# A change to a kernel

A Trainium2 kernel in raw Bass. Each change is traced through the code before it is run; then its result is given, and at the end why.

## The inputs

From the reference program:

~~~python
D_MODEL = 1024
BATCH = 1
SEQ = 256
DEPTH = 2
GRID_W = 64
CTX_LEN = 256
N_MIXERS = 2
HEAD_SIZE = 64
N_HEADS = D_MODEL // HEAD_SIZE
DECAY_LORA = 64
ICLR_LORA = 64
VRES_LORA = 32
GATE_LORA = 128
GN_EPS = 64e-5
N_DIR = 2
CHUNK = 128
SG_GROUPS = 16
SG_FFN = 4 * D_MODEL
SG_HALF = SG_FFN // 2
N_EXPERTS = 16
N_EXPERT_GROUPS = 4
TOP_K = 2
EXPERT_FFN = 512
N_MOD = 6
NORM_EPS = 1e-6
LN_EPS = 1e-5
kernel_name = "hybrid_rwkv7_chunksgu_groupmoe_prefix"
~~~

The reference program's inputs, by name, type and shape:

~~~text
x: float32 [1, 256, 1024]
c: float32 [1, 1024]
ctx: float32 [1, 256, 1024]
c_ctx: float32 [1024]
w_mod: float32 [2, 1024, 6144]
b_mod: float32 [2, 6144]
norm1_g: float32 [2, 1024]
norm2_g: float32 [2, 1024]
rw_mu: float32 [1, 6, 1024]
rw_wr: float32 [1, 1024, 1024]
rw_wk: float32 [1, 1024, 1024]
rw_wv: float32 [1, 1024, 1024]
rw_wo: float32 [1, 1024, 1024]
rw_w0: float32 [1, 2, 1024]
rw_w1: float32 [1, 2, 1024, 64]
rw_w2: float32 [1, 2, 64, 1024]
rw_a0: float32 [1, 2, 1024]
rw_a1: float32 [1, 2, 1024, 64]
rw_a2: float32 [1, 2, 64, 1024]
rw_v0: float32 [0, 1024]
rw_v1: float32 [0, 1024, 32]
rw_v2: float32 [0, 32, 1024]
rw_g1: float32 [1, 1024, 128]
rw_g2: float32 [1, 128, 1024]
rw_kk: float32 [1, 1024]
rw_ka: float32 [1, 1024]
rw_rk: float32 [1, 16, 64]
rw_lnx_g: float32 [1, 1024]
rw_lnx_b: float32 [1, 1024]
sg_w_in: float32 [1, 1024, 4096]
sg_b_in: float32 [1, 4096]
sg_ln_g: float32 [1, 2048]
sg_ln_b: float32 [1, 2048]
sg_w_s: float32 [1, 16, 128, 128]
sg_b_s: float32 [1, 16, 128]
sg_w_out: float32 [1, 2048, 1024]
w_router: float32 [1024, 16]
router_bias: float32 [16]
ex_w_gate: float32 [2, 16, 1024, 512]
ex_w_up: float32 [2, 16, 1024, 512]
ex_w_down: float32 [2, 16, 512, 1024]
final_g: float32 [1024]
~~~

## The kernel

This version passes the check below. Parts that the changes do not touch are left out, as marked.

~~~python
import concourse.bass as bass
from concourse import mybir
from contextlib import ExitStack
from math import exp
F32 = mybir.dt.float32
ACT = mybir.ActivationFunctionType
ALU = mybir.AluOpType
AX = mybir.AxisListType
P = 128
D = 1024
KT = D // P
T = 256
NT = T // P
HEADS, HS = 16, 64
# ... lines 15 to 17 left out
HALF = 2048
VG = HALF // P
# ... lines 20 to 22 left out
UNIT = 4096
RING = 6
DECAY = exp(-0.5)
LEVELS = [2, 4, 8, 16, 32, 64]
def bc(ap, dim, shape):
    return ap.unsqueeze(dim).broadcast_to(shape)
def build(nc, A, out):
    ctx = ExitStack()
    with ctx:
        def sem(name):
            return ctx.enter_context(nc.semaphore(name))
        ARENA = 53184
        arena = ctx.enter_context(nc.sbuf_tensor("arena", [P, ARENA], F32))
        psum = ctx.enter_context(nc.psum_tensor("psum", [P, 8 * 512], F32))
        def bank(i):
            return psum[:, 512 * i:512 * i + 512]
        class Place:
            def __init__(self, at):
                self.at = at
            def __call__(self, *dims):
# ... lines 43 to 45 left out
                ap = arena[:, self.at:self.at + n]
                self.at += n
                assert self.at <= ARENA, self.at
# ... lines 49 to 51 left out
                    ap = ap.rearrange("p (a b c) -> p a b c", b=dims[1], c=dims[2])
                return ap
        keep = Place(0)
        ident = keep(P)
        ones = keep(P)
# ... lines 57 to 63 stand in the diff
        before = keep(P)
        iota = keep(P)
        wr = keep(KT, EXPERTS)
        rbias = keep(EXPERTS)
        route = keep(512)
        plan = keep(2, 9).bitcast(mybir.dt.int32)
        KEEP_END = keep.at
        c_cols, ctx_cols = cols[:, 0, 0:8], cols[:, 0, 8:16]
# ... lines 72 to 75 left out
        kk_cols, ka_cols, rk_cols = cols[:, 0, 80:88], cols[:, 0, 88:96], cols[:, 0, 96:104]
# ... lines 77 to 79 left out
        RING_AT = KEEP_END
        ring = [arena[:, RING_AT + UNIT * s:RING_AT + UNIT * (s + 1)] for s in range(RING)]
        rw = Place(KEEP_END)
        kT = rw(KT, 2 * T)
        kkT = rw(KT, 2 * T)
        hones = rw(P)
# ... lines 86 to 90 left out
        tanw = rw(2 * T)
        loa = rw(2 * T)
        sigg = rw(T)
        lora2 = rw(3, D)
        omka = rw(KT)
        rksel = rw(KT, 2)
        smid, send = rw(KT), rw(KT)
        lmid, lend = rw(KT), rw(KT)
        bonus = rw(NT, HEADS)
# ... lines 100 to 105 stand in the diff
        xx = pj(KT, 2 * T)
        xj = [pj(KT, 2 * T), pj(KT, 2 * T)]
        slots2 = [pj(UNIT), pj(UNIT)]
# ... lines 109 to 116 stand in the diff
        buf1, buf2 = ck(HEADS, P), ck(HEADS, P)
        X, XT, T1 = ck(HEADS, P), ck(HEADS, P), ck(HEADS, P)
        sig, icl, D0, D1, E2 = ck(KT, P), ck(KT, P), ck(KT, P), ck(KT, P), ck(KT, P)
        W, U, S = ck(D), ck(D), ck(KT, P)
        yo = Place(TEMP_AT)
# ... lines 122 to 124 left out
        mx = Place(RING_AT + RING * UNIT)
# ... lines 126 to 128 left out
        gm = Place(mx.at)
# ... lines 130 to 137 left out
        ye = mx(D)
        uT = gm(VG, T)
        vtok = gm(NT, HALF)
        wsT = mx(VG, P)
        brow = mx(3, HALF)
        bsrow = mx(VG * P)
# ... lines 144 to 161 stand in the diff
        pr_mm, pr_ev = sem("pairs_done"), sem("pairs_masked")
        w1_mm, w1_ev = sem("w1_done"), sem("w1_ready")
        y1_mm, y1_ev = sem("y1_done"), sem("y1_added")
        xt2_r, tp_mm, tp_ev = sem("xt2_ready"), sem("x_transpose"), sem("xt_ready")
        t1_mm, t1_ev, x_mm, x_ev = map(sem, ("merge_nx", "merge_nx_masked", "merge_xnx", "merge_x_ready"))
        w_mm, w_ev, u_mm, u_ev, y_mm, y_ev, s_mm, s_ev, s_mid = map(sem, (
            "w_state_done", "w_ready", "u_done", "u_ready", "y_done", "y_added", "state_done", "state_next", "state_mid"))
        wo_in, ln_in = sem("wo_in"), sem("lnx_in")
        g_mm, g_ev, var_r, sd_r, y_r, y_T, yg_r, o_mm, x_r = map(sem, (
            "gate_done", "gate_ready", "var_ready", "sd_ready", "y_normed", "y_transposed", "yg_ready", "mixer_out_done", "x_mixed"))
        lg_mm, sc_r, m_r, rank_mm, ht_mm, ht_r, plan_r, moe_x = map(sem, (
            "logits_done", "scores_ready", "choice_ready", "ranks_done", "h_tok_transposed", "h_tok_ready",
            "plan_ready", "x_after_moe"))
        class Pass:
            def __init__(self, name):
                (self.picked, self.turned, self.given, self.gathered, self.staged, self.gate, self.up, self.silu,
                 self.hidden, self.hidden_turned, self.hidden_ready, self.down, self.out, self.scattered) = (
                    sem(f"{name}_{x}") for x in (
# ... lines 180 to 182 left out
        more_in = [sem(f"moe{l}_more_weights") for l in range(2)]
        gm_in = sem("gmlp_rows_in")
        u_pj, u_gl, v_pj, v_add, v_gl, v_ln0, v_sd, v_ln, ws_tr, ws_ev, sp_mm, sp_ev, go_mm = map(sem, (
            "u_proj", "u_gelu", "v_proj", "v_biased", "v_gelu", "v_var", "v_sd", "v_normed", "ws_transposed", "ws_ready",
            "spatial_done", "spatial_gated", "gmlp_out"))
        f_T, f_ev, stored = sem("out_transposed"), sem("out_ready"), sem("out_stored")
        CONSTS = [0]
        U_MOD0, U_EX0, U_MOD1 = 0, 12, 60
        U_WIN, U_WS, U_WOUT, U_EX1 = 72, 80, 81, 85
        U_EX = [U_EX0, U_EX1]
        def landed(eng, n):
            eng.wait_ge(loaded[n % RING], 16 * (n // RING + 1))
# ... lines 195 to 202 left out
            eng.wait_ge(plan_r, 2 * (l + 1))
            return eng.value_load(plan[0:1, l, 0:1], min_val=0, max_val=MORE)
        block = ctx.enter_context(nc.Block())
        @block.sync
        def _(sp):
# ... lines 208 to 222 stand in the diff
                             A[w][0].rearrange("(k p) (h f) -> h p k f", p=P, f=512)[h]).then_inc(pslot[n % 2], 16)
                if n == 1:
                    sp.wait_ge(mod_done, 12)
                    for i, w in enumerate(("rw_w1", "rw_a1")):
                        for d in range(2):
                            sp.dma_start(lora1[:, i, :, 64 * d:64 * d + 64],
                                         A[w][0, d].rearrange("(k p) c -> p k c", p=P)).then_inc(lora1_in, 16)
                    sp.dma_start(lora1[:, 2, :, :], A["rw_g1"][0].rearrange("(k p) c -> p k c", p=P))\
                      .then_inc(lora1_in, 16)
                    for i, w in enumerate(("rw_w2", "rw_a2")):
                        for d in range(2):
                            sp.dma_start(lora2[64 * d:64 * d + 64, i, :], A[w][0, d]).then_inc(lora2_in, 16)
                    sp.dma_start(lora2[:, 2, :], A["rw_g2"][0]).then_inc(lora2_in, 16)
            sp.wait_ge(til_r, 8)
            for h in range(2):
                sp.dma_start(wo[h].rearrange("p (k f) -> p k f", f=512),
                             A["rw_wo"][0].rearrange("(k p) (h f) -> h p k f", p=P, f=512)[h]).then_inc(wo_in, 16)
            sp.wait_ge(y_ev, 4)
            sp.dma_start(lng, A["rw_lnx_g"][0].partition_broadcast(P)).then_inc(ln_in, 16)
            sp.dma_start(lnb, A["rw_lnx_b"][0].partition_broadcast(P)).then_inc(ln_in, 16)
            def experts(l):
                src = [A["ex_w_gate"][l].rearrange("(i e) (k p) f -> i e p k f", p=P, e=2),
                       A["ex_w_up"][l].rearrange("(i e) (k p) f -> i e p k f", p=P, e=2),
                       A["ex_w_down"][l].rearrange("(i e) (k p) f -> i e p k f", p=P, e=2)]
                used = (moe_s[l].gate, moe_s[l].up, moe_s[l].down)
                def fetch(j, e, i, done):
                    s = ring[(U_EX[l] + 2 * j + e) % RING]
                    sp.dma_start(s.rearrange("p (k f) -> p k f", f=src[j].shape[-1]), src[j][i, e]).then_inc(done, 16)
                for j in range(3):
                    for e in range(2):
                        n = U_EX[l] + 2 * j + e
                        if l == 1:
                            sp.wait_ge(*freed[n - RING])
                        fetch(j, e, 0, loaded[n % RING])
                with sp.Fori(1, PAIRS) as i:
                    for j in range(3):
                        sp.wait_ge(used[j], i)
                        for e in range(2):
                            fetch(j, e, i, loaded[(U_EX[l] + 2 * j + e) % RING])
# ... lines 262 to 278 left out
            for u in range(12):
                freed[U_MOD1 + u] = (mod_done, 12 + u + 1)
# ... lines 281 to 287 left out
            for u in range(12):
                if u < RING:
                    sp.wait_ge(freed[U_MOD1 + u - RING], n_more + PAIRS)
                else:
                    sp.wait_ge(*freed[U_MOD1 + u - RING])
                unit(U_MOD1 + u, A["w_mod"][1].rearrange("(k p) (u f) -> u p k f", p=P, f=512)[u])
            sp.dma_start(brow[:, 0, :], A["sg_b_in"][0, HALF:2 * HALF].partition_broadcast(P)).then_inc(gm_in, 16)
            sp.dma_start(brow[:, 1, :], A["sg_ln_g"][0].partition_broadcast(P)).then_inc(gm_in, 16)
            sp.dma_start(brow[:, 2, :], A["sg_ln_b"][0].partition_broadcast(P)).then_inc(gm_in, 16)
            sp.dma_start(bsrow[0:1, :], A["sg_b_s"][0].rearrange("(a g) i -> a (g i)", a=1)).then_inc(gm_in, 16)
            for u in range(8):
                sp.wait_ge(*freed[U_WIN + u - RING])
                unit(U_WIN + u, A["sg_w_in"][0].rearrange("(k p) (u f) -> u p k f", p=P, f=512)[u])
            sp.wait_ge(*freed[U_WS - RING])
            s = U_WS % RING
            sp.dma_start(ring[s][:, 0:VG * P].rearrange("p (g j) -> p g j", j=P),
                         A["sg_w_s"][0].rearrange("g i j -> i g j")).then_inc(loaded[s], 16)
            for u in range(4):
                sp.wait_ge(*freed[U_WOUT + u - RING])
                unit(U_WOUT + u, A["sg_w_out"][0].rearrange("(u k p) f -> u p k f", p=P, k=4)[u])
            experts(1)
            sp.wait_ge(f_ev, 2)
            sp.dma_start(out[0].rearrange("(t p) d -> p t d", p=P), tok_out).then_inc(stored, 16)
# ... lines 311 to 327 stand in the diff
            def make(ins):
                made[0] += 1
                ins.then_inc(cst, 1)
                pool.wait_ge(cst, made[0])
            make(pool.memset(ident, 0.0))
            make(pool.memset(ones, 1.0))
            for i, v in enumerate((1e-6, 64e-5, 1e-5)):
# ... lines 335 to 340 left out
            make(pool.affine_select(out=ident, in_=ident, compare_op=ALU.not_equal, fill=1.0, base=0,
# ... lines 342 to 344 left out
            CONSTS[0] = made[0]
            pool.wait_ge(mod_done, 12)
            make(pool.memset(hones, 0.0))
# ... lines 348 to 350 left out
            make(pool.memset(rksel, 0.0))
            for h in range(2):
                make(pool.memset(hones[64 * h:64 * h + 64, 64 * h:64 * h + 64], 1.0))
            for d, (step, cm) in enumerate(((1, -1), (-1, 1))):
# ... lines 355 to 359 left out
            for d in range(2):
                for i, m in enumerate([1] + LEVELS):
# ... lines 362 to 368 left out
                                        pattern=[[-2 * m, P // (2 * m)], [0, m]], channel_multiplier=1))
            for d, m, v in views:
                first = m if d == 0 else 0
                make(pool.affine_select(out=v, in_=v, compare_op=ALU.is_ge, fill=0.0, base=first + m - 1,
                                        pattern=[[2 * m, P // (2 * m)], [0, m]], channel_multiplier=-1))
# ... lines 374 to 402 stand in the diff
                    hf, t = (q - 8) // 4, (q - 8) % 4
                    ins = act.copy(V[:, t, 512 * hf:512 * hf + 512], src)
                elif q < 24:
                    ins = act.copy(rT[:, q - 16, :], src[:, 0:T])
                elif q == 24:
                    ins = act.activation(tanw, src, ACT.Tanh)
                elif q == 25:
                    ins = act.copy(loa, src)
# ... lines 411 to 418 stand in the diff
                for m in range(8):
                    act.wait_ge(z_mm, 4 * n + m // 4 + 1)
                    if m == 0 and n > 0:
                        act.wait_ge(bk_tok, 4 * handed_before(n))
# ... lines 423 to 430 left out
                act.activation(smid, lmid, ACT.Exp, scale=-DECAY).then_inc(e_r, 1)
                act.activation(send, lend, ACT.Exp, scale=-DECAY).then_inc(e_r, 1)
                act.wait_ge(d0_r, n + 1)
                act.activation(E2, D1, ACT.Exp, scale=DECAY).then_inc(e_r, 1)
                act.activation(D0, D0, ACT.Exp, scale=-DECAY).then_inc(e_r, 1)
                act.wait_ge(e_r, 5 * n + 3)
                act.activation(D1, D1, ACT.Exp, scale=-DECAY).then_inc(e_r, 1)
                if not last:
                    for j, dst in enumerate((Btok, Btok, Ktok, Ktok)):
                        act.wait_ge(bk_T, 4 * handed_before(n) + j + 1)
                        act.copy(dst[:, 512 * (j % 2):512 * (j % 2) + 512], bank(4 + j)).then_inc(bk_tok, 1)
                act.wait_ge(w1_mm, 2 * n + 2)
                act.copy(W, psum[:, 0:1024]).then_inc(w1_ev, 1)
                for i in range(6):
                    for g in range(4):
                        act.wait_ge(tp_mm, 24 * n + 4 * i + g + 1)
                        dst = X if i == 0 else XT
                        act.copy(dst[:, 4 * g:4 * g + 4, :], bank(2 * g).rearrange("p (a b) -> p a b", b=P)).then_inc(tp_ev, 1)
                act.wait_ge(u_mm, 2 * n + 2)
                act.copy(U, psum[:, 1024:2048]).then_inc(u_ev, 1)
            act.wait_ge(g_mm, 4)
            act.copy(gT, psum[:, 2048:4096].rearrange("p (k t) -> p k t", t=T)).then_inc(g_ev, 1)
            act.wait_ge(var_r, 1)
            act.activation(yr, yv, ACT.Sqrt).then_inc(sd_r, 1)
            def router(l):
                act.wait_ge(lg_mm, l + 1)
                act.activation(route[:, 0:32], bank(1)[:, 0:32], ACT.Sigmoid).then_inc(sc_r, 1)
                for b in range(4):
                    act.wait_ge(ht_mm, 4 * l + b + 1)
                    act.copy(h2tok[:, b // 2, 512 * (b % 2):512 * (b % 2) + 512], bank(4 + b)).then_inc(ht_r, 1)
            def pair(Q, q):
                act.wait_ge(Q.gathered, q + 1)
                act.copy(xs, psum[:, 2048:3072].rearrange("p (k t) -> p k t", t=P)).then_inc(Q.staged, 1)
                act.wait_ge(Q.gate, q + 1)
                act.activation(sg, bank(4), ACT.Silu).then_inc(Q.silu, 1)
                act.wait_ge(Q.hidden_turned, q + 1)
                act.copy(heT, bank(6).rearrange("p (k t) -> p k t", t=P)).then_inc(Q.hidden_ready, 1)
            def moe(l):
                Q = moe_s[l]
                for b in range(4):
                    act.wait_ge(Q.turned, b + 1)
                    act.copy(giveT[:, 2 * b:2 * b + 2, :], bank(4 + b).rearrange("p (a t) -> p a t", t=T)).then_inc(Q.given, 1)
# ... lines 473 to 475 left out
                with act.Fori(0, MORE) as i:
                    with act.If(n_more > i):
                        act.wait_ge(Q.turned, i + 5)
                        act.copy(giveT[:, 0, :], bank(4)[:, 0:T]).then_inc(Q.given, 1)
                        pair(Q, i + PAIRS)
            act.wait_ge(x_r, 1)
# ... lines 482 to 487 stand in the diff
                act.wait_ge(u_pj, m // 2 * 2 + 2)
                act.activation(uT[:, m, :], bank(m // 2)[:, T * (m % 2):T * (m % 2) + T], ACT.Gelu,
                               bias=bu_cols[:, m:m + 1]).then_inc(u_gl, 1)
            for q in range(8):
# ... lines 492 to 494 left out
            for b in range(4):
                act.wait_ge(ws_tr, b + 1)
                act.copy(wsT[:, 4 * b:4 * b + 4, :], bank(b).rearrange("p (a j) -> p a j", j=P)).then_inc(ws_ev, 1)
            act.wait_ge(v_ln0, 2)
            act.activation(rstd, mv[:, :, 1], ACT.Sqrt, bias=epsc[:, 2:3]).then_inc(v_sd, 1)
            act.wait_ge(x_r, 2)
            norm(4, xT, sq, rs)
# ... lines 502 to 504 left out
            norm(5, xT, sq, rs)
            for t in range(2):
                act.wait_ge(f_T, 2 * t + 2)
                act.copy(tok_out[:, t, :], psum[:, 1024 + 1024 * t:2048 + 1024 * t]).then_inc(f_ev, 1)
        @block.vector
        def _(dve):
            steps = [0]
            def link(ins):
                steps[0] += 1
                ins.then_inc(dst, 1)
                dve.wait_ge(dst, steps[0])
            def send_step(ins):
# ... lines 517 to 523 stand in the diff
                m = modc[:, l, :, :]
                todo = [(0, m[:, 8:16, 1], n1_cols[0]), (1, m[:, 8:16, 0], n1_cols[0]), (2, m[:, 32:40, 0], n2_cols[0])] if l == 0 \
                    else [(3, m[:, 8:16, 0], n1_cols[1]), (4, m[:, 32:40, 0], n2_cols[1])]
                for i, sc, g in todo:
# ... lines 528 to 537 stand in the diff
                    else:
                        ins = dve.tensor_scalar(dest[:, k, :], dest[:, k, :], scale[:, k:k + 1], shift[:, k:k + 1], ALU.mult, ALU.add)
                    if k < KT - 1:
# ... lines 541 to 549 stand in the diff
                                       (Hh, KT, slice(0, T - 1), slice(1, T), slice(T - 1, T))):
                send_step(dve.tensor_tensor(xx[:, a:b, to], H[:, a:b, fr], H[:, a:b, to], ALU.subtract))
                send_step(dve.tensor_scalar(xx[:, a:b, edge], H[:, a:b, edge], -1.0, None, ALU.mult))
            for qd in range(4):
                for k in range(2 * qd, 2 * qd + 2):
                    hl, xl = H[:, k, T:2 * T], xx[:, k, T:2 * T]
                    if qd < 2:
                        g = lambda v: v.rearrange("p (r c) -> p r c", c=GRID_W)
                        to, fr = (slice(1, GRID_W), slice(0, GRID_W - 1))[::1 if qd == 0 else -1]
                        edge = slice(0, 1) if qd == 0 else slice(GRID_W - 1, GRID_W)
                        send_step(dve.tensor_tensor(g(xl)[:, :, to], g(hl)[:, :, fr], g(hl)[:, :, to], ALU.subtract))
                        send_step(dve.tensor_scalar(g(xl)[:, :, edge], g(hl)[:, :, edge], -1.0, None, ALU.mult))
                    else:
                        to, fr = (slice(GRID_W, T), slice(0, T - GRID_W))[::1 if qd == 2 else -1]
                        edge = slice(0, GRID_W) if qd == 2 else slice(T - GRID_W, T)
# ... lines 565 to 572 stand in the diff
                for k in range(KT):
# ... lines 574 to 597 stand in the diff
                tok = slice(P * c, P * c + P)
                dve.wait_ge(z_sig, 16 * n + 16)
                rev = slice(None, None, -1) if d else slice(None)
                for m in range(KT):
                    send_step(dve.tensor_tensor_scan(D1[:, m, rev], ones[:, rev], sig[:, m, rev], 0.0, ALU.mult, ALU.add))
                dve.wait_ge(dst, steps[0])
# ... lines 604 to 611 left out
                send_step(dve.tensor_tensor(BT, kkT[:, :, tok], icl, ALU.mult))
                for m in range(KT):
                    send_step(dve.tensor_scalar(KTl[:, m, :], icl[:, m, :], ka_cols[:, m:m + 1], omka[:, m:m + 1], ALU.mult, ALU.add))
                dve.wait_ge(dst, steps[0])
                link(dve.tensor_tensor(KTl, KTl, kT[:, :, tok], ALU.mult))
# ... lines 617 to 620 left out
                send_step(dve.scalar_tensor_tensor(out=AT, in0=kkT[:, :, tok], scalar=-1.0, in1=D0, op0=ALU.mult, op1=ALU.mult))
                send_step(dve.tensor_tensor(BT, BT, E2, ALU.mult))
                if lat:
                    send_step(dve.tensor_tensor(RT, rT[:, :, P * (c - 2):P * (c - 1)], D1, ALU.mult))
                dve.wait_ge(dst, steps[0])
# ... lines 626 to 633 left out
                if lat:
                    dve.wait_ge(bon_mm, nl + 1)
                    dve.tensor_tensor(bonus[:, c - 2, :], bonus[:, c - 2, :], bank(0)[:, 0:16], ALU.add).then_inc(bon_ev, 1)
                def masked(dest, b, mask, q):
                    dve.wait_ge(pr_mm, q)
                    dve.tensor_tensor(dest, bank(b).rearrange("p (a t) -> p a t", t=P), bc(mask, 1, [P, 4, P]), ALU.mult).then_inc(pr_ev, 1)
# ... lines 640 to 657 left out
                for g in range(4):
# ... lines 659 to 661 left out
                    dve.tensor_tensor(XT[:, hd, :], XT[:, hd, :], bc(ident, 1, [P, 4, P]), ALU.add).then_inc(xt2_r, 1)
                for l in range(6):
# ... lines 664 to 668 left out
                    for g in range(4):
                        hd = slice(4 * g, 4 * g + 4)
                        dve.wait_ge(x_mm, 24 * n + 4 * l + g + 1)
                        dest = (X if l < 5 else XT)[:, hd, :]
                        if l == 0 or l == 5:
                            dve.wait_ge(tp_ev, 24 * n + (4 * (0 if l == 0 else 5)) + g + 1)
                        dve.tensor_tensor(dest, dest, bank(2 * g + 1).rearrange("p (a t) -> p a t", t=P), ALU.add).then_inc(x_ev, 1)
# ... lines 676 to 717 left out
            def residual(src, gate, s, q0, done, fin):
                for m in range(KT):
                    dve.wait_ge(s, q0 + (m // 2 * 2 + 2 if done else 1))
                    ins = dve.scalar_tensor_tensor(out=xT[:, m, :], in0=src(m), scalar=gate[:, m:m + 1], in1=xT[:, m, :],
# ... lines 722 to 724 left out
                    else:
                        dve.wait_ge(dst, steps[0])
# ... lines 727 to 729 left out
            def router(l):
                dve.wait_ge(small_in, 32)
                dve.wait_ge(sc_r, l + 1)
                dve.wait_ge(cst, CONSTS[0])
                R = route
# ... lines 735 to 739 left out
                hi, lo = R[:, 64:80].rearrange("p (g e) -> p g e", e=2), R[:, 80:96].rearrange("p (g e) -> p g e", e=2)
# ... lines 741 to 834 left out
            def pair(Q, q):
# ... lines 836 to 839 left out
                dve.tensor_copy(ye, psum[:, 3072:4096]).then_inc(Q.out, 1)
# ... lines 841 to 855 left out
            norm(2, xT, h2T, gs[:, 2, :], modc[:, 0, 24:32, 0], rs)
# ... lines 857 to 860 left out
            norm(3, xT, h2T, gs[:, 3, :], modc[:, 1, 0:8, 0], rs)
# ... lines 862 to 866 left out
            for t in range(2):
                for u in range(4):
                    dve.wait_ge(v_gl, 2 * u + t + 1)
                    send_step(dve.bn_stats(stat[:, t, u, :], vtok[:, t, 512 * u:512 * u + 512]))
                dve.wait_ge(dst, steps[0])
# ... lines 872 to 874 left out
            link(dve.reciprocal(rstd, rstd))
# ... lines 876 to 883 left out
            residual(halfbank(0), modc[:, 1, 16:24, 0], go_mm, 3, False, x_r)
            dve.wait_ge(x_r, 2)
            norm(4, xT, h2T, gs[:, 4, :], modc[:, 1, 24:32, 0], rs)
# ... lines 887 to 889 left out
            norm(5, xT, h2T, fin_cols, None, rs)
        @block.tensor
        def _(pe):
            def product(dest, lhs, rhs, k):
# ... lines 894 to 966 stand in the diff
                return 8 * (h // 8) + 4 * (h % 2) + h % 8 // 2
            def rows_of(h):
                return slice(64 * (h % 2), 64 * (h % 2) + 64)
            for n, (d, c) in enumerate(STEPS):
                lat, last, first = c >= 2, n % 4 == 3, n % 4 == 0
                nl, ns = lat_before(n), handed_before(n)
                rows = slice(64 * d, 64 * d + 64)
# ... lines 974 to 977 left out
                for i, src in enumerate((tanw, loa)):
                    for m in range(8):
                        mm = pe.matmul(psum[:, 1024 * i + P * m:1024 * i + P * m + P], lora2[rows, i, P * m:P * m + P],
                                       src[rows, P * c:P * c + P], start=True, stop=True)
                        if m % 4 == 3:
                            mm.then_inc(z_mm, 1)
                if lat:
                    pe.wait_ge(prod_r, nl + 1)
                    pe.wait_ge(z_sig, 16 * n + 16)
                    for m in range(8):
                        mm = pe.matmul(bank(0)[:, 2 * m:2 * m + 2], sig[:, m, :], rksel[:, m, :], start=True, stop=True)
# ... lines 989 to 995 left out
                if not last:
                    for j, src in enumerate((BT, BT, KTl, KTl)):
                        for m in range(4):
                            mm = pe.transpose(bank(4 + j)[:, P * m:P * m + P], src[:, 4 * (j % 2) + m, :], ident)
# ... lines 1000 to 1111 left out
            def router(l, q):
                pe.wait_ge(n_h, q + 1)
# ... lines 1114 to 1124 left out
                R = bank(3)
# ... lines 1126 to 1175 left out
            def moe(l):
                def weights(i):
                    def wait(j):
                        for e in range(2):
                            n = U_EX[l] + 2 * j + e
                            at = 16 * (n // RING + 1)
                            pe.wait_ge(loaded[n % RING], at if i is None else i * 16 + at)
# ... lines 1183 to 1197 left out
                with pe.Fori(0, MORE) as i:
                    with pe.If(n_more > i):
                        pe.wait_ge(Q.picked, i * 11 + 15)
                        for t in range(NT):
                            mm = pe.transpose(bank(4)[:, P * t:P * t + P], gpick[:, t, 0:P], ident)
                        mm.then_inc(Q.turned, 1)
                        gather(Q, None, i + 5)
                        expert_pair(l, Q, i + PAIRS, lambda j: pe.wait_ge(more_in[l], i * 96 + 96))
                        scatter(Q, i + PAIRS, 0)
# ... lines 1207 to 1213 stand in the diff
            pe.wait_ge(moe_x, 8)
            for m in range(16):
                n = U_WIN + m // 4
                landed(pe, n)
                w = ring[n % RING].rearrange("p (k f) -> p k f", f=512)
                product(bank(m // 2)[:, T * (m % 2):T * (m % 2) + T], lambda k: w[:, k, P * (m % 4):P * (m % 4) + P],
                        lambda k: h2T[:, k, :], KT).then_inc(u_pj, 1)
            for q in range(8):
                u, t = q // 2, q % 2
                n = U_WIN + 4 + u
                landed(pe, n)
                pe.wait_ge(u_gl, 2 * q + 2)
                w = ring[n % RING].rearrange("p (k f) -> p k f", f=512)
                product(bank(q), lambda k: h2T[:, k, P * t:P * t + P], lambda k: w[:, k, :], KT).then_inc(v_pj, 1)
            landed(pe, U_WS)
            wsr = ring[U_WS % RING][:, 0:VG * P].rearrange("p (g j) -> p g j", j=P)
            for b in range(4):
                pe.wait_ge(v_add, b + 1)
                for a in range(4):
                    mm = pe.transpose(bank(b)[:, P * a:P * a + P], wsr[:, 4 * b + a, :], ident)
# ... lines 1234 to 1237 left out
            for g in range(VG):
                if g >= 8:
                    pe.wait_ge(sp_ev, g // 2 * 2 - 6)
                for t in range(2):
                    dest = bank(4 + g // 2 % 4)[:, T * (g % 2) + P * t:T * (g % 2) + P * t + P]
                    pe.matmul(dest, vtok[:, t, P * g:P * g + P], wsT[:, g, :], start=True, stop=False)
                    mm = pe.matmul(dest, ones[0:1, :], bsrow[0:1, P * g:P * g + P], start=False, stop=True)
                mm.then_inc(sp_mm, 1)
            for u in range(4):
                n = U_WOUT + u
                landed(pe, n)
                pe.wait_ge(sp_ev, 4 * u + 4)
                w = ring[n % RING].rearrange("p (k f) -> p k f", f=D)
# ... lines 1251 to 1262 left out
            pe.wait_ge(n_h, 6)
# ... lines 1264 to 1287 left out
~~~

## The check

Each version is built for the chip and then run in the instruction-level simulator with its race detector on. The run must end, and the outputs must be finite and agree with the reference within bounds. A version can fail by a data race, a semaphore race, a deadlock, NaN or inf, wrong values, a read of memory that it has not written, or a refusal by the build. The simulator fills memory that was never written with NaN and refuses most reads of bytes that still belong to an earlier tile. The race detector takes semaphore waits and drains, with what follows from them, as order. Queue order serves between TensorE's matmuls and transposes, except in the row-tile case below; on another engine it does not order a compute instruction's write after an earlier compute instruction's read, whatever the distance. It also counts as data races, when nothing orders them, two engines on one PSUM bank and 32-partition quadrant, reads included; two matmuls from different row tiles of one tiling mode into one bank and quadrant; and two Pool instructions in which different Q7 cores both read or both write the same 16 partitions, the cores being counted from each operand's start partition. A wait on an engine's compute instruction covers its earlier compute instructions. Most reads of SBUF or PSUM bytes last written under another tensor's name are refused, padding included.

## Change 1, to the kernel above

~~~diff
--- before.py
+++ after.py
@@ -57,7 +57,8 @@
         xT = keep(KT, T)
         cols = keep(3, P)
         modc = keep(2, 48, 2)
-        silc = keep(KT, 2)
+        silc = keep(KT, 32)
+        modsel = keep(2)
         gs = keep(5, KT)
         epsc = keep(4)
         tie = keep(16)
@@ -100,6 +101,7 @@
         Yacc = rw(NT, D)
         TEMP_AT = rw.at
         wo = [arena[:, KEEP_END + UNIT * s:KEEP_END + UNIT * (s + 1)] for s in range(2)]
+        kk_tmp = [tanw, loa]
         lora1 = arena[:, TEMP_AT - NT * D:TEMP_AT + 1024].rearrange("p (w k c) -> p w k c", w=3, c=P)
         pj = Place(TEMP_AT + 1024)
         hT = pj(KT, 2 * T)
@@ -109,8 +111,10 @@
         xtok = arena[:, pj.at - 4 * UNIT:pj.at - 3 * UNIT].rearrange("p (t d) -> p t d", d=D)
         xcT = xx[:, 0:4, :].rearrange("p a b -> p (a b)").rearrange("p (k t) -> p k t", t=T)
         sq0 = xx[:, 4:8, :].rearrange("p a b -> p (a b)").rearrange("p (k t) -> p k t", t=T)
+        crow = arena[0:16, pj.at - UNIT + 384:pj.at - UNIT + 512]
         prow = arena[:, pj.at - UNIT:pj.at - UNIT + 3 * P].rearrange("p (a b) -> p a b", b=P)
-        rs0 = arena[:, pj.at - 3 * UNIT:pj.at - 3 * UNIT + T]
+        modrow0 = arena[:, pj.at - UNIT + 512:pj.at - UNIT + 512 + 1024].rearrange("p (a b) -> p a b", b=512)
+        rs0 = [arena[:, pj.at - 3 * UNIT + T * i:pj.at - 3 * UNIT + T * i + T] for i in range(2)]
         ck = Place(TEMP_AT)
         AT, BT, KTl, RT = ck(KT, P), ck(KT, P), ck(KT, P), ck(KT, P)
         Btok, Ktok = ck(D), ck(D)
@@ -144,18 +148,20 @@
         stat = mx(2, 4, 6)
         mv = mx(2, 2)
         rstd = mx(2)
+        modrow1 = ye.rearrange("p (a b) -> p a b", b=512)
         tok_out = h2tok
         cst = sem("constants_made")
         rows_in, x_in, small_in, lora1_in, lora2_in = map(sem, ("rows_in", "x_in", "small_in", "lora1_in", "lora2_in"))
         rows_T, cols_ready, sil_ready = sem("rows_transposed"), sem("cols_ready"), sem("silu_ready")
         x_T, xT_ready = sem("x_transposed"), sem("xT_ready")
         loaded = [sem(f"unit_loaded{s}") for s in range(RING)]
-        mod_done = sem("mod_unit_done")
+        mod_done, mod_row, mod_cols = sem("mod_unit_done"), sem("mod_row_ready"), sem("mod_cols_done")
+        c_in, c_T, silc0 = sem("c_in"), sem("c_transposed"), sem("silu_zeros")
         n_sq, n_ss, n_rt, n_h = sem("norm_squares"), sem("norm_sum"), sem("norm_root"), sem("norm_ready")
         dst = sem("dve_step")
         xj_ready, pj_mm, pj_ev = sem("mix_ready"), sem("proj_done"), sem("proj_evacuated")
         pslot = [sem("proj_loaded0"), sem("proj_loaded1")]
-        kk_sq, kk_ss, kk_mx, kk_rt, kk_ready = map(sem, ("kk_squares", "kk_sums", "kk_max", "kk_root", "kk_ready"))
+        kk_raw, kk_sq, kk_ss, kk_mx, kk_rt, kk_ready = map(sem, ("kk_raw", "kk_squares", "kk_sums", "kk_max", "kk_root", "kk_ready"))
         z_mm, z_sig, lmid_r, d0_r, e_r = map(sem, ("z_done", "z_sigmoid", "mid_ready", "log_excl", "exps_ready"))
         til_r, prod_r, bon_mm, bon_ev = map(sem, ("tilde_ready", "bonus_prod", "bonus_done", "bonus_added"))
         bk_T, bk_tok = sem("tok_transposed"), sem("tok_ready")
@@ -208,15 +214,19 @@
             def unit(n, src):
                 sp.dma_start(ring[n % RING].rearrange("p (k f) -> p k f", f=src.shape[-1]), src)\
                   .then_inc(loaded[n % RING], 16)
-            sp.dma_start(xtok[:, 0:2, :], A["ctx"][0].rearrange("(t p) d -> p t d", p=P)).then_inc(x_in, 16)
-            sp.dma_start(xtok[:, 2:4, :], A["x"][0].rearrange("(t p) d -> p t d", p=P)).then_inc(x_in, 16)
+            for i, name in enumerate(("c", "c_ctx")):
+                src = A[name].rearrange("a b -> (a b)") if len(A[name].shape) == 2 else A[name]
+                sp.dma_start(crow[8 * i:8 * i + 8, :], src.rearrange("(r p) -> r p", p=P)).then_inc(c_in, 16)
             for u in range(12):
+                if u == RING:
+                    for i, name in enumerate(("ctx", "x")):
+                        sp.dma_start(xtok[:, 2 * i:2 * i + 2, :], A[name][0].rearrange("(t p) d -> p t d", p=P)).then_inc(x_in, 16)
                 if u >= RING:
                     sp.wait_ge(mod_done, u - RING + 1)
                 unit(U_MOD0 + u, A["w_mod"][0].rearrange("(k p) (u f) -> u p k f", p=P, f=512)[u])
             for n, (w, h) in enumerate([(w, h) for w in ("rw_wk", "rw_wv", "rw_wr") for h in range(2)]):
-                if n == 0:
-                    sp.wait_ge(x_T, 16)
+                if n == 1:
+                    sp.wait_ge(mod_cols, 12)
                 if n >= 2:
                     sp.wait_ge(pj_mm, 4 * (n - 1))
                 sp.dma_start(slots2[n % 2].rearrange("p (k f) -> p k f", f=512),
@@ -311,17 +321,6 @@
             sp.wait_ge(stored, 16)
         @block.gpsimd
         def _(pool):
-            at = 0
-            for name, n in (("c", 8), ("c_ctx", 8), ("norm1_g", 16), ("norm2_g", 16), ("rw_w0", 16), ("rw_a0", 16),
-                            ("rw_kk", 8), ("rw_ka", 8), ("rw_rk", 8), ("final_g", 8)):
-                src = A[name]
-                while len(src.shape) > 1:
-                    src = src.rearrange("a b c -> (a b c)") if len(src.shape) == 3 else src.rearrange("a b -> (a b)")
-                pool.dma_start(prow[at:at + n, 0, :], src.rearrange("(r p) -> r p", p=P)).then_inc(rows_in, 16)
-                at += n
-            pool.dma_start(prow[at:at + 16, 0, :], A["sg_b_in"][0, 0:HALF].rearrange("(r p) -> r p", p=P)).then_inc(rows_in, 16)
-            pool.dma_start(prow[0:96, 1, :], A["b_mod"].rearrange("l (r p) -> (l r) p", p=P)).then_inc(rows_in, 16)
-            pool.dma_start(prow[0:48, 2, :], A["rw_mu"][0].rearrange("j (r p) -> (j r) p", p=P)).then_inc(rows_in, 16)
             pool.dma_start(wr, A["w_router"].rearrange("(k p) e -> p k e", p=P)).then_inc(small_in, 16)
             pool.dma_start(rbias, A["router_bias"].partition_broadcast(P)).then_inc(small_in, 16)
             made = [0]
@@ -374,29 +373,55 @@
             CONSTS.append(made[0])
         @block.scalar
         def _(act):
+            at = 0
+            for name, n in (("c", 8), ("c_ctx", 8), ("norm1_g", 16), ("norm2_g", 16), ("rw_w0", 16), ("rw_a0", 16),
+                            ("rw_kk", 8), ("rw_ka", 8), ("rw_rk", 8), ("final_g", 8)):
+                src = A[name]
+                while len(src.shape) > 1:
+                    src = src.rearrange("a b c -> (a b c)") if len(src.shape) == 3 else src.rearrange("a b -> (a b)")
+                act.dma_start(prow[at:at + n, 0, :], src.rearrange("(r p) -> r p", p=P)).then_inc(rows_in, 16)
+                at += n
+            act.dma_start(prow[at:at + 16, 0, :], A["sg_b_in"][0, 0:HALF].rearrange("(r p) -> r p", p=P)).then_inc(rows_in, 16)
+            act.dma_start(prow[0:96, 1, :], A["b_mod"].rearrange("l (r p) -> (l r) p", p=P)).then_inc(rows_in, 16)
+            act.dma_start(prow[0:48, 2, :], A["rw_mu"][0].rearrange("j (r p) -> (j r) p", p=P)).then_inc(rows_in, 16)
+            act.wait_ge(cst, CONSTS[0])
+            act.wait_ge(c_T, 1)
+            act.wait_ge(silc0, 1)
+            act.activation(silc[:, :, 0], bank(4)[:, 0:8], ACT.Silu).then_inc(sil_ready, 1)
+            act.activation(silc[:, :, 1], bank(4)[:, 8:16], ACT.Silu).then_inc(sil_ready, 1)
+            def mod_rows(l, us):
+                rows = (modrow0, modrow1)[l]
+                for u in us:
+                    act.wait_ge(mod_done, 12 * l + u + 1)
+                    if u >= 2:
+                        act.wait_ge(mod_cols, 12 * l + u - 1)
+                    act.copy(rows[:, u % 2, :], bank(5 + u % 2)).then_inc(mod_row, 1)
+            mod_rows(0, range(2))
             act.wait_ge(rows_T, 3)
-            act.wait_ge(cst, CONSTS[0])
             for i in range(3):
                 n = (P, 96, 48)[i]
                 act.copy(cols[:, i, 0:n], bank(0)[:, P * i:P * i + n]).then_inc(cols_ready, 1)
-            act.wait_ge(cols_ready, 3)
-            act.activation(silc[:, :, 0], c_cols, ACT.Silu).then_inc(sil_ready, 1)
-            act.activation(silc[:, :, 1], ctx_cols, ACT.Silu).then_inc(sil_ready, 1)
+            mod_rows(0, range(2, 8))
             for b in range(8):
                 act.wait_ge(x_T, 4 * b + 4)
                 dst = xcT if b < 4 else xT
-                act.copy(dst[:, 2 * (b % 4):2 * (b % 4) + 2, :], bank(b).rearrange("p (a t) -> p a t", t=T)).then_inc(xT_ready, 1)
+                act.copy(dst[:, 2 * (b % 4):2 * (b % 4) + 2, :], bank(b % 4).rearrange("p (a t) -> p a t", t=T)).then_inc(xT_ready, 1)
+            mod_rows(0, range(8, 12))
             def norm(q, src, sqb, rsb):
                 act.activation(sqb, src, ACT.Square).then_inc(n_sq, 1)
                 act.wait_ge(n_ss, q + 1)
                 act.activation(rsb, bank(0)[:, 0:T], ACT.Sqrt, bias=epsc[:, 0:1], scale=1.0 / D).then_inc(n_rt, 1)
             act.wait_ge(xT_ready, 8)
-            norm(0, xcT, sq0, rs0)
-            act.wait_ge(n_h, 1)
-            norm(1, xT, sq0, rs0)
+            norm(0, xcT, sq0, rs0[0])
+            norm(1, xT, sq0, rs0[1])
+            def kk_root(m):
+                act.wait_ge(kk_mx, m + 1)
+                act.activation(kk_tmp[m % 2], kk_tmp[m % 2], ACT.Sqrt).then_inc(kk_rt, 1)
             for q in range(27):
                 act.wait_ge(pj_mm, q + 1)
-                src = bank(q % 8)
+                src = bank(q % 7)
+                if q == 24:
+                    act.wait_ge(kk_ready, 1)
                 if q < 8:
                     ins = act.copy(kT[:, q, :], src)
                 elif q < 16:
@@ -411,8 +436,8 @@
                 else:
                     ins = act.activation(sigg, src[:, 0:T], ACT.Sigmoid)
                 ins.then_inc(pj_ev, 1)
-            act.wait_ge(kk_mx, 8)
-            act.activation(xj[1], xj[1], ACT.Sqrt).then_inc(kk_rt, 1)
+                if 10 <= q < 18:
+                    kk_root(q - 10)
             for n, (d, c) in enumerate(STEPS):
                 lat, last = c >= 2, n % 4 == 3
                 nl = lat_before(n)
@@ -482,6 +507,7 @@
             norm(2, xT, sq, rs)
             router(0)
             moe(0)
+            mod_rows(1, range(12))
             act.wait_ge(moe_x, 8)
             norm(3, xT, sq, rs)
             for m in range(16):
@@ -517,7 +543,7 @@
                 steps[0] += 1
                 ins.then_inc(dst, 1)
             def mods(l):
-                dve.wait_ge(mod_done, 12 * (l + 1))
+                dve.wait_ge(mod_cols, 12 * (l + 1))
                 dve.wait_ge(cols_ready, 3)
                 link(dve.tensor_tensor(modc[:, l, :, :], bank(7)[:, 0:96].rearrange("p (a b) -> p a b", b=2),
                                        bc(bm_cols[l], 2, [P, 48, 2]), ALU.add))
@@ -528,10 +554,11 @@
                     ins = dve.scalar_tensor_tensor(out=gs[:, i, :], in0=sc, scalar=1.0, in1=g, op0=ALU.add, op1=ALU.mult)
                     send_step(ins)
                 dve.wait_ge(dst, steps[0])
-            def norm(q, src, dest, scale, shift, rsb):
+            def normed(q, src, dest, rsb):
                 dve.wait_ge(n_rt, q + 1)
                 link(dve.reciprocal(rsb, rsb))
                 link(dve.tensor_tensor(dest, src, bc(rsb, 1, [P, KT, T]), ALU.mult))
+            def modulated(dest, scale, shift):
                 for k in range(KT):
                     if shift is None:
                         ins = dve.tensor_scalar(dest[:, k, :], dest[:, k, :], scale[:, k:k + 1], None, ALU.mult)
@@ -541,9 +568,17 @@
                         send_step(ins)
                 dve.wait_ge(dst, steps[0])
                 ins.then_inc(n_h, 1)
+            def norm(q, src, dest, scale, shift, rsb):
+                normed(q, src, dest, rsb)
+                modulated(dest, scale, shift)
+            dve.memset(silc, 0.0).then_inc(silc0, 1)
+            dve.wait_ge(cst, CONSTS[0])
+            link(dve.tensor_reduce(modsel, ident.rearrange("p (j w) -> p w j", w=32)[:, 0:2, :], AX.X, ALU.add))
+            normed(0, xcT, hT[:, :, 0:T], rs0[0])
+            normed(1, xT, hT[:, :, T:2 * T], rs0[1])
             mods(0)
-            norm(0, xcT, hT[:, :, 0:T], gs[:, 0, :], modc[:, 0, 0:8, 1], rs0)
-            norm(1, xT, hT[:, :, T:2 * T], gs[:, 1, :], modc[:, 0, 0:8, 0], rs0)
+            modulated(hT[:, :, 0:T], gs[:, 0, :], modc[:, 0, 0:8, 1])
+            modulated(hT[:, :, T:2 * T], gs[:, 1, :], modc[:, 0, 0:8, 0])
             dve.wait_ge(n_h, 2)
             H, Hh = hT, KT // 2
             for a, b, to, fr, edge in ((0, Hh, slice(1, T), slice(0, T - 1), slice(0, 1)),
@@ -565,8 +600,34 @@
                         send_step(dve.tensor_tensor(xl[:, to], hl[:, fr], hl[:, to], ALU.subtract))
                         send_step(dve.tensor_scalar(xl[:, edge], hl[:, edge], -1.0, None, ALU.mult))
             dve.wait_ge(dst, steps[0])
+            def kk_norms():
+                dve.wait_ge(pj_ev, 8)
+                dve.wait_ge(cst, CONSTS[1])
+                for m in range(KT):
+                    dve.tensor_scalar(kkT[:, m, :], kT[:, m, :], kk_cols[:, m:m + 1], None, ALU.mult).then_inc(kk_raw, 1)
+                dve.wait_ge(kk_raw, 8)
+                def squares(m):
+                    dve.tensor_tensor(kk_tmp[m % 2], kkT[:, m, :], kkT[:, m, :], ALU.mult).then_inc(kk_sq, 1)
+                squares(0)
+                squares(1)
+                for m in range(KT):
+                    tmp = kk_tmp[m % 2]
+                    dve.wait_ge(kk_ss, m + 1)
+                    dve.tensor_scalar(tmp, bank(7), 1e-24, None, ALU.max).then_inc(kk_mx, 1)
+                    dve.wait_ge(kk_rt, m + 1)
+                    link(dve.reciprocal(tmp, tmp))
+                    link(dve.tensor_tensor(kkT[:, m, :], kkT[:, m, :], tmp, ALU.mult))
+                    if m + 2 < KT:
+                        squares(m + 2)
+                link(dve.tensor_scalar(omka, ka_cols, -1.0, 1.0, ALU.mult, ALU.add))
+                for h in range(2):
+                    link(dve.tensor_copy(rksel[64 * h:64 * h + 64, :, h], rk_cols[64 * h:64 * h + 64, :]))
+                dve.memset(bonus, 0.0).then_inc(kk_ready, 1)
+                dve.wait_ge(kk_ready, 1)
             read_by = (8, 16, 24, 25, 26, 27)
             for i, j in enumerate((2, 3, 0, 1, 4, 5)):
+                if i == 3:
+                    kk_norms()
                 if i >= 2:
                     dve.wait_ge(pj_mm, read_by[i - 2])
                 lo = T if j in (0, 5) else 0
@@ -574,24 +635,6 @@
                     dve.scalar_tensor_tensor(out=xj[i % 2][:, k, lo:2 * T], in0=xx[:, k, lo:2 * T],
                                              scalar=mu_cols[j][:, k:k + 1], in1=H[:, k, lo:2 * T],
                                              op0=ALU.mult, op1=ALU.add).then_inc(xj_ready, 1)
-            dve.wait_ge(pj_ev, 27)
-            dve.wait_ge(cst, CONSTS[1])
-            for k in range(KT):
-                send_step(dve.tensor_scalar(kkT[:, k, :], kT[:, k, :], kk_cols[:, k:k + 1], None, ALU.mult))
-            dve.wait_ge(dst, steps[0])
-            for k in range(KT):
-                dve.tensor_tensor(xj[0][:, k, :], kkT[:, k, :], kkT[:, k, :], ALU.mult).then_inc(kk_sq, 1)
-            for k in range(KT):
-                dve.wait_ge(kk_ss, k + 1)
-                dve.tensor_scalar(xj[1][:, k, :], bank(k), 1e-24, None, ALU.max).then_inc(kk_mx, 1)
-            dve.wait_ge(kk_rt, 1)
-            link(dve.reciprocal(xj[1], xj[1]))
-            link(dve.tensor_tensor(kkT, kkT, xj[1], ALU.mult))
-            link(dve.tensor_scalar(omka, ka_cols, -1.0, 1.0, ALU.mult, ALU.add))
-            for h in range(2):
-                send_step(dve.tensor_copy(rksel[64 * h:64 * h + 64, :, h], rk_cols[64 * h:64 * h + 64, :]))
-            dve.memset(bonus, 0.0).then_inc(kk_ready, 1)
-            dve.wait_ge(kk_ready, 1)
             for n, (d, c) in enumerate(STEPS):
                 lat, last, first = c >= 2, n % 4 == 3, n % 4 == 0
                 nl, ns = lat_before(n), handed_before(n)
@@ -894,73 +937,105 @@
                 for i in range(k):
                     mm = pe.matmul(dest, lhs(i), rhs(i), start=(i == 0), stop=(i == k - 1))
                 return mm
+            def mod_unit(l, u):
+                n = (U_MOD0, U_MOD1)[l] + u
+                landed(pe, n)
+                if u >= 2:
+                    pe.wait_ge(mod_row, 12 * l + u - 1)
+                for k in range(KT):
+                    at = slice(32 * (k % 4), 32 * (k % 4) + 32)
+                    mm = pe.matmul(bank(5 + u % 2)[at, :], silc[:, k, :], ring[n % RING][:, 512 * k:512 * k + 512],
+                                   start=(k < 4), stop=(k >= 4))
+                mm.then_inc(mod_done, 1)
+            def mod_turn(l, u):
+                pe.wait_ge(mod_row, 12 * l + u + 1)
+                for m in range(4):
+                    j = 4 * u + m
+                    mm = pe.matmul(bank(7)[:, 2 * j:2 * j + 2], (modrow0, modrow1)[l][:, u % 2, P * m:P * m + P], modsel,
+                                   start=True, stop=True)
+                mm.then_inc(mod_cols, 1)
             pe.wait_ge(cst, CONSTS[0])
-            pe.wait_ge(rows_in, 16 * 13)
-            for i in range(3):
-                n = (P, 96, 48)[i]
-                pe.transpose(bank(0)[:, P * i:P * i + n], prow[0:n, i, :], ident[0:n, 0:n]).then_inc(rows_T, 1)
-            pe.wait_ge(cols_ready, 3)
-            pe.wait_ge(x_in, 32)
-            for b in range(8):
-                for a in range(2):
-                    for t in range(2):
-                        k = 2 * (b % 4) + a
-                        pe.transpose(bank(b)[:, T * a + P * t:T * a + P * t + P],
-                                     xtok[:, 2 * (b // 4) + t, P * k:P * k + P], ident).then_inc(x_T, 1)
-            def modulation(l):
+            pe.wait_ge(c_in, 32)
+            pe.transpose(bank(4)[:, 0:16], crow, ident[0:16, 0:16]).then_inc(c_T, 1)
+            pe.wait_ge(sil_ready, 2)
+            pe.wait_ge(dst, 1)
+            for u in range(12):
+                mod_unit(0, u)
+                if u:
+                    mod_turn(0, u - 1)
+                if u == 1:
+                    pe.wait_ge(rows_in, 16 * 13)
+                    for i in range(3):
+                        n = (P, 96, 48)[i]
+                        pe.transpose(bank(0)[:, P * i:P * i + n], prow[0:n, i, :], ident[0:n, 0:n]).then_inc(rows_T, 1)
+                if u == 7:
+                    pe.wait_ge(cols_ready, 3)
+                    pe.wait_ge(x_in, 32)
+                    for b in range(8):
+                        if b >= 4:
+                            pe.wait_ge(xT_ready, b - 3)
+                        for a in range(2):
+                            for t in range(2):
+                                k = 2 * (b % 4) + a
+                                pe.transpose(bank(b % 4)[:, T * a + P * t:T * a + P * t + P],
+                                             xtok[:, 2 * (b // 4) + t, P * k:P * k + P], ident).then_inc(x_T, 1)
+            mod_turn(0, 11)
+            def modulation1():
                 for u in range(12):
-                    landed(pe, (U_MOD0, U_MOD1)[l] + u)
-                    w = ring[((U_MOD0, U_MOD1)[l] + u) % RING].rearrange("p (k f) -> p k f", f=512)
-                    for m in range(4):
-                        j = 4 * u + m
-                        mm = product(bank(7)[:, 2 * j:2 * j + 2], lambda k: w[:, k, P * m:P * m + P], lambda k: silc[:, k, :], KT)
-                    mm.then_inc(mod_done, 1)
+                    mod_unit(1, u)
+                    if u:
+                        mod_turn(1, u - 1)
+                mod_turn(1, 11)
             def norm(q, sqb):
                 pe.wait_ge(n_sq, q + 1)
                 product(bank(0)[:, 0:T], lambda k: ones, lambda k: sqb[:, k, :], KT).then_inc(n_ss, 1)
-            pe.wait_ge(sil_ready, 2)
             pe.wait_ge(xT_ready, 8)
-            modulation(0)
             norm(0, sq0)
+            pe.wait_ge(n_rt, 1)
             norm(1, sq0)
             pe.wait_ge(n_rt, 2)
             def slot(n):
                 pe.wait_ge(pslot[n % 2], 16 * (n // 2 + 1))
                 return slots2[n % 2].rearrange("p (k f) -> p k f", f=512)
+            def kk_sum(m):
+                pe.wait_ge(kk_sq, m + 1)
+                if m:
+                    pe.wait_ge(kk_mx, m)
+                pe.matmul(bank(7), hones, kk_tmp[m % 2], start=True, stop=True).then_inc(kk_ss, 1)
             q = 0
             for m in range(8):
                 if m % 4 == 0:
                     w = slot(m // 4)
                 if m == 0:
                     pe.wait_ge(xj_ready, 8)
-                product(bank(q % 8), lambda k: w[:, k, P * (m % 4):P * (m % 4) + P], lambda k: xj[0][:, k, :], KT).then_inc(pj_mm, 1)
+                if q >= 7:
+                    pe.wait_ge(pj_ev, q - 6)
+                product(bank(q % 7), lambda k: w[:, k, P * (m % 4):P * (m % 4) + P], lambda k: xj[0][:, k, :], KT).then_inc(pj_mm, 1)
                 q += 1
             pe.wait_ge(xj_ready, 16)
             for hf in range(2):
                 w = slot(2 + hf)
                 for t in range(4):
-                    pe.wait_ge(pj_ev, q - 7)
-                    product(bank(q % 8), lambda k: xj[1][:, k, P * t:P * t + P], lambda k: w[:, k, :], KT).then_inc(pj_mm, 1)
+                    pe.wait_ge(pj_ev, q - 6)
+                    product(bank(q % 7), lambda k: xj[1][:, k, P * t:P * t + P], lambda k: w[:, k, :], KT).then_inc(pj_mm, 1)
                     q += 1
+                    kk_sum(q - 9)
             pe.wait_ge(xj_ready, 24)
             for m in range(8):
                 if m % 4 == 0:
                     w = slot(4 + m // 4)
-                pe.wait_ge(pj_ev, q - 7)
-                product(bank(q % 8)[:, 0:T], lambda k: w[:, k, P * (m % 4):P * (m % 4) + P], lambda k: xj[0][:, k, T:2 * T], KT).then_inc(pj_mm, 1)
+                pe.wait_ge(pj_ev, q - 6)
+                product(bank(q % 7)[:, 0:T], lambda k: w[:, k, P * (m % 4):P * (m % 4) + P], lambda k: xj[0][:, k, T:2 * T], KT).then_inc(pj_mm, 1)
                 q += 1
             pe.wait_ge(lora1_in, 80)
             for i in range(3):
                 pe.wait_ge(xj_ready, 32 + 8 * i)
-                pe.wait_ge(pj_ev, q - 7)
+                pe.wait_ge(pj_ev, q - 6)
                 src = xj[(1, 0, 1)[i]]
                 lo = T if i == 2 else 0
-                product(bank(q % 8)[:, 0:2 * T - lo], lambda k: lora1[:, i, k, :], lambda k: src[:, k, lo:2 * T], KT).then_inc(pj_mm, 1)
+                product(bank(q % 7)[:, 0:2 * T - lo], lambda k: lora1[:, i, k, :], lambda k: src[:, k, lo:2 * T], KT).then_inc(pj_mm, 1)
                 q += 1
             pe.wait_ge(pj_ev, q)
-            for k in range(KT):
-                pe.wait_ge(kk_sq, k + 1)
-                pe.matmul(bank(k), hones, xj[0][:, k, :], start=True, stop=True).then_inc(kk_ss, 1)
             pe.wait_ge(kk_ready, 1)
             pe.wait_ge(lora2_in, 80)
             def place(h):
@@ -1207,7 +1282,7 @@
             norm(2, sq)
             router(0, 2)
             moe(0)
-            modulation(1)
+            modulation1()
             norm(3, sq)
             pe.wait_ge(n_h, 4)
             pe.wait_ge(n_rt, 4)
~~~

### Trace

1. The hunks, in order.
- Keep region: `silc` grows to `keep(KT, 32)` and `modsel = keep(2)` is new, so +242 words.
- Views: `kk_tmp = [tanw, loa]`. `crow` and `modrow0` sit beside `prow` in the last UNIT of `pj`, and there are two `rs0`. `modrow1` is a view of `ye`.
- Semaphores: `mod_row`, `mod_cols`, `c_in`, `c_T`, `silc0`, `kk_raw`.
- SP: `crow` loads come first, `xtok` loads move to u == 6, and projection slot 1 waits for `mod_cols` 12.
- Pool: the 13 row loads move to ACT.
- ACT: Silu reads bank 4, `mod_rows` copies banks 5/6, x copies use banks 0-3, projections use `q % 7`, and `kk_root` is interleaved.
- DVE: `norm` is split, `silc` is cleared, `modsel` is reduced, and `kk_norms` runs before i = 3.
- PE: `mod_unit`/`mod_turn`, `kk_sum` on bank 7, and `modulation1`.

2. Space. `ARENA` stays 53184 words while every place after `modsel` moves up 242 words (968 bytes). Several allocation lines (86 to 90, 126 to 137) are left out, so the total cannot be formed. The growth is small; this remains an unseen risk only.

3. Overlay in the last UNIT of `pj`, which is `slots2[1]`. `prow` takes words 0-383, `crow` 384-511, `modrow0` 512-1535, all disjoint. The weight load into it is n = 1, after `sp.wait_ge(mod_cols, 12)`. That is the last `mod_turn`, and PE's reads of `prow` and `crow` come earlier in its order. Slot 0 lies between `pj.at - 2*UNIT` and `pj.at - UNIT`. `xtok` is in `xj[0]` and `rs0` in `xj[1]`, so dropping the `x_T` wait at n = 0 exposes nothing.

4. Is the column-tiled matmul legal and right? `lhsT` is [128, 32], the output is at partitions 0/32/64/96 of bank 5 or 6, and N = 512. k = 0..3 start in four quadrants; k = 4..7 accumulate in the same four. The Trainium skill (PSUM page) says a starting matmul clears bits per bank and quadrant written, so k = 1 leaves quadrant 0 alone. K is 128 in all, so there are no different row tiles. All 128 partitions are written because M is 32, and columns 2..31 of `silc` are zero from `dve.memset(silc, 0.0)`. ACT waits for `silc0` before column 0 or 1, and PE waits for `sil_ready` 2.

5. Values. `modsel[p, w]` sums `ident[p, 32j+w]` over j, so it is 1 when p % 32 == w. `mod_turn` gives sum over p of `rows[p, 128m+i] * modsel[p, w]`, which adds quadrants holding k = j and j+4. This is the full product, at column 2(4u+m)+w of bank 7, the layout `mods` reads. `crow` rows 0-7 are c and 8-15 are c_ctx, matching bank 4 columns 0:8 and 8:16.

6. `pe.wait_ge(dst, 1)`: can another increment meet it? The first `dst` increment on DVE is the `tensor_reduce` link, since the memset before it uses `silc0`. Only DVE raises `dst`. Closed.

7. Modulation pipeline by counts.
- u = 0: PE unit 0 gives `mod_done` 1, and ACT copies bank 5.
- u = 1: unit 1, then turn 0 waits for `mod_row` 1. Row transposes follow; ACT after two copies waits for `rows_T` 3.
- u = 7: unit 7 waits for `mod_row` 6. ACT's copy 7 needs `mod_done` 8 and `mod_cols` 6 (turn 5, already done). PE turn 6 needs `mod_row` 7. The x transposes follow; b = 4 waits for `xT_ready` 1, produced from `x_T` 4.
- u = 11: ACT needs `mod_done` 12 and `mod_cols` 10, which is turn 9 in trip 10. Turn 11 waits for `mod_row` 12.
Bank 5+u%2 is rewritten only after copy u-2, and the row half only after turn u-2. No cycle appears.

8. Banks 0-3. Bank 0 holds the transposed rows; `pe.wait_ge(cols_ready, 3)` precedes x. The x bank b%4 is rewritten after `xT_ready` b-3, exactly the copy of b-4. `norm(0)` follows `xT_ready` 8.

9. The norms. ACT no longer waits for `n_h` 1. Is `sq0` overwritten while read? Square 1 follows `act.wait_ge(n_ss, 1)`, the end of PE's read. Bank 0 is rewritten after `n_rt` 1. The root result now has its own `rs0[1]`, so DVE's use of `rs0[0]` is undisturbed. `hT` may lie over ring bytes, but `n_rt` 1 follows all PE modulation. `xx` is rewritten after `n_h` 2, past both ACT and PE reads.

10. Projections. At index q ≥ 7, `pj_ev` q-6 covers the reader of index q-7 in the same bank. Banks 5/6 are clear through `mod_row` 12, bank 7 through DVE's `mods` before `xj_ready`.

11. kk interleave: does it deadlock? `kk_sum(m)` follows projection index m+8 and needs square m. Square m needs `kk_rt` m-1, which ACT gives in trip m+8 on `pj_mm` m+9. PE completed that product just before `kk_sum(m)`. For m = 7: square 7 needs root 5, ACT trip 15, `pj_mm` 16, available. Root 6 in trip 16 needs `pj_mm` 17; PE's index 16 needs `xj_ready` 24 (i = 2 ran before `kk_norms`) and `pj_ev` 10. Root 7 needs `kk_mx` 8 from `kk_ss` 8. DVE entering `kk_norms` needs `pj_ev` 8 and Pool constants only. All are met.

12. kk hazards. `tmp` goes DVE square, PE read (`kk_ss`), DVE max, ACT root (`kk_rt`), DVE reciprocal and multiply linked, then square m+2. Bank 7 is rewritten only after `kk_mx` m. `kkT` is written after `kk_raw` 8, and the square's read is covered through `kk_ss`. `tanw` is written as Tanh output after `act.wait_ge(kk_ready, 1)`.

13. The removed `dve.wait_ge(pj_ev, 27)`: may DVE write chunk buffers over live `xj`? Its first chunk write follows `dve.wait_ge(z_sig, 16 * n + 16)`. That comes from ACT after `z_mm`, and PE had passed `pj_ev` 27 and `xj_ready` 48. This orders DVE's old reads as well.

14. Layer 1. `modrow1` is `ye`. ACT's first copy waits for `mod_done` 13, after the last scatter in PE order, so `ye` has been consumed. Banks 5-7 carry expert gate/up/down data, whose readers feed `ye`; the scatter body is left out, but it reads `ye` and so must follow `Q.out`. Unit 1 thresholds are 12+u-1 for rows, and ACT begins at `mod_cols` 13 for u = 2 (turn 0 gives 13). Later `uT` writes follow `u_pj`, after all turns. DVE waits for `mod_cols` 24.

15. Row loads: ten plus three DMAs reach 16*13. They write disjoint rows and are waited in full; so are `c_in` 32 and `x_in` 32. ACT's queue may issue plain copies.

16. Weighing. No fault follows from the printed lines. The riskiest new access is ACT's overwrite of `ye` as `modrow1`, closed by `act.wait_ge(mod_done, 12 * l + u + 1)`. What remains is the unseen arena total and the rank of `c`/`c_ctx`. The forecast is that the version passes.

Verdict before the run: it passes the check (chance of passing: 83 in 100).

### Result

The version passed the check.

## Why change 1 passed

A near version deadlocked:

~~~text
DeadlockException: Deadlock detected!
simulate(): machine quiescent with 41 timeline(s) still parked — deadlock:
  core 0 I-1728: parked on SemWait { wait: SyncWait { sync_type: semaphore, id: 125, ant_name: Some("norm_root"), wait_mode: sem_ge_imm, wait_value: Some(1), wait_reg: None }, receive_overhead_ns: 7 }
  core 0 I-411: parked on SemWait { wait: SyncWait { sync_type: semaphore, id: 117, ant_name: Some("mod_unit_done"), wait_mode: sem_ge_imm, wait_value: Some(12), wait_reg: None }, receive_overhead_ns: 35 }
[cut]
~~~

From that version to this one:

~~~diff
--- before.py
+++ after.py
@@ -390,9 +390,4 @@
             act.activation(silc[:, :, 0], bank(4)[:, 0:8], ACT.Silu).then_inc(sil_ready, 1)
             act.activation(silc[:, :, 1], bank(4)[:, 8:16], ACT.Silu).then_inc(sil_ready, 1)
-            act.wait_ge(rows_T, 3)
-            act.wait_ge(cst, CONSTS[0])
-            for i in range(3):
-                n = (P, 96, 48)[i]
-                act.copy(cols[:, i, 0:n], bank(0)[:, P * i:P * i + n]).then_inc(cols_ready, 1)
             def mod_rows(l, us):
                 rows = (modrow0, modrow1)[l]
@@ -402,5 +397,10 @@
                         act.wait_ge(mod_cols, 12 * l + u - 1)
                     act.copy(rows[:, u % 2, :], bank(5 + u % 2)).then_inc(mod_row, 1)
-            mod_rows(0, range(8))
+            mod_rows(0, range(2))
+            act.wait_ge(rows_T, 3)
+            for i in range(3):
+                n = (P, 96, 48)[i]
+                act.copy(cols[:, i, 0:n], bank(0)[:, P * i:P * i + n]).then_inc(cols_ready, 1)
+            mod_rows(0, range(2, 8))
             for b in range(8):
                 act.wait_ge(x_T, 4 * b + 4)
~~~

The easiest place to break is where ACT's order meets PE's. PE runs `mod_unit(0, 0)`, then at u = 1 `mod_unit(0, 1)` and `mod_turn(0, 0)`, which waits for `mod_row` 1. Only after that does it issue the three row transposes that raise `rows_T` to 3. In the passing version ACT runs `mod_rows(0, range(2))` before `act.wait_ge(rows_T, 3)`. Its two copies need only `mod_done` 1 and 2, so `mod_row` reaches 2 and PE goes on to the transposes.

The near version put `act.wait_ge(rows_T, 3)` before `mod_rows(0, range(8))`. ACT then waits for PE's transposes while PE waits for ACT's first copy, and `mod_done` stops at 2. The message fits: I-411 waits for `mod_unit_done` 12, likely Pool's `pool.wait_ge(mod_done, 12)`; I-1728 waits for `norm_root` 1, likely DVE's `normed(0, ...)`. Both are downstream, and the printed part names neither wait of the cycle.

The rule comes from the code: each engine's stream blocks at its own wait, so two streams must not each put the awaited increment behind their own wait. Splitting the rows at 2 breaks the cycle. The rest of the range, 2 to 7, needs `mod_cols` up to 6, which turns 0 to 5 give before PE's x transposes.

On a chip. No chip run of this version is shown, and a pass in the simulator leaves that open.

The trace in hindsight. The forecast was right. Step 7 decided it: it set "turn 0 waits for `mod_row` 1" before the transposes and ACT's two copies before `rows_T` 3, the very order the near version lacked. Step 14 is false in "Banks 5-7 carry expert gate/up/down data": ACT's `act.activation(sg, bank(4), ACT.Silu)` puts the gate in bank 4. Step 2 is false in listing "126 to 137" as left out, since `gm = Place(mx.at)` between them is printed. Step 14's scatter order rested on left-out lines, as did step 2's open total. The pass settles for the simulator that the arena fits, that the rank of `c`/`c_ctx` is handled, and that the reuse of `ye` is ordered.

To carry over. When a change interleaves a software-pipelined handshake with a separate block on two engines, walk both streams to the first trip that waits back, and check that the awaited increment is not behind the other engine's wait for the separate block.
